# A change to a kernel

A Trainium2 kernel in raw Bass. Each change is traced through the code before it is run; then its result is given, and at the end why.

## The inputs

From the reference program:

~~~python
D_MODEL = 2048
BATCH = 1
SEQ = 512
DEPTH = 2
D_MIX = D_MODEL
N_GROUPS = 4
GROUP_W = D_MIX // N_GROUPS
ROPE_THETA = 500000.0
NORM_EPS = 1e-6
Q_BLOCK = 128
RW_HEAD = 64
RW_HEADS = GROUP_W // RW_HEAD
RW_DECAY_LORA = 32
RW_A_LORA = 32
RW_V_LORA = 32
RW_GN_EPS = 64e-5
RW_COLS = 3 * GROUP_W + RW_DECAY_LORA + RW_A_LORA
ML_HEADS = 4
ML_HEAD = GROUP_W // ML_HEADS
ML_CONV = 4
ML_CHUNK = 64
ML_COLS = 4 * GROUP_W + 2 * ML_HEADS
MLA_HEADS = 4
MLA_V = GROUP_W // MLA_HEADS
MLA_NOPE = 128
MLA_ROPE = 64
MLA_QK = MLA_NOPE + MLA_ROPE
MLA_Q_LORA = 384
MLA_KV_LORA = 256
MLA_COLS = MLA_Q_LORA + MLA_KV_LORA + MLA_ROPE
DA_HEADS = 4
DA_V = GROUP_W // DA_HEADS
DA_QK = DA_V // 2
DA_ROT = DA_QK // 4
DA_COLS = 3 * GROUP_W
IN_WIDTHS = (D_MIX, RW_COLS, ML_COLS, MLA_COLS, DA_COLS)
N_IN = sum(IN_WIDTHS)
kernel_name = 'hybrid_rwkv7_mlstm_mla_diffattn_parallel_heads'
~~~

The reference program's inputs, by name, type and shape:

~~~text
x: float32 [1, 512, 2048]
norm_g: float32 [2, 2048]
w_in: float32 [2, 2048, 7944]
w_out: float32 [2, 2048, 2048]
branch_beta: float32 [2, 4]
rw_mu: float32 [2, 1600]
rw_w0: float32 [2, 512]
rw_w_up: float32 [2, 32, 512]
rw_a0: float32 [2, 512]
rw_a_up: float32 [2, 32, 512]
rw_v0: float32 [1, 512]
rw_v_dn: float32 [1, 512, 32]
rw_v_up: float32 [1, 32, 512]
rw_k_k: float32 [2, 512]
rw_k_a: float32 [2, 512]
rw_r_k: float32 [2, 8, 64]
rw_ln_w: float32 [2, 512]
rw_ln_b: float32 [2, 512]
ml_conv_w: float32 [2, 4, 1024]
ml_conv_b: float32 [2, 1024]
ml_i_b: float32 [2, 4]
ml_f_b: float32 [2, 4]
ml_norm_g: float32 [2, 512]
mla_q_norm_g: float32 [2, 384]
mla_kv_norm_g: float32 [2, 256]
mla_w_q_b: float32 [2, 384, 768]
mla_w_kv_b: float32 [2, 256, 1024]
mla_q_g: float32 [2, 192]
mla_k_g: float32 [2, 192]
da_q_g: float32 [2, 64]
da_k_g: float32 [2, 64]
da_lq1: float32 [2, 64]
da_lk1: float32 [2, 64]
da_lq2: float32 [2, 64]
da_lk2: float32 [2, 64]
da_sub_g: float32 [2, 128]
~~~

## The kernel

This version passes the check below. Parts that the changes do not touch are left out, as marked.

~~~python
from contextlib import ExitStack
import math
import numpy as np
import concourse.bass as bass
from concourse import mybir
BF16 = mybir.dt.bfloat16
F32 = mybir.dt.float32
F32R = mybir.dt.float32r
ALU = mybir.AluOpType
ACT = mybir.ActivationFunctionType
AX = mybir.AxisListType.X
P = 128
D, T, DEPTH = 2048, 512, 2
NT = T // P
KT = D // P
G = 512
EPS = 1e-6
GN_EPS = 64e-5
HEADS = 4
RW_CHUNK = 64
NCH = T // RW_CHUNK
LEVELS = (2, 4, 8, 16, 32)
MASKED = -1e30
Z0 = 0
RW0 = D
RW_COLS = 3 * G + 64
# ... lines 27 to 29 left out
N_IN = DA0 + 3 * G
LANE = 32
PIECES = (
# ... lines 33 to 44 left out
NG = len(PIECES)
TOKEN_MAJOR = (G_MLV, G_DAV)
KV1, KPE_LORA, GATES = (4 * G_MISC + j for j in range(3))
STEPS = NG * KT
EARLY_K = 12
OUT_PARTS = ((0, EARLY_K), (EARLY_K, KT))
OUT = [(4 * q + c, c, k, k == k0, k == k1 - 1) for q, (k0, k1) in enumerate(OUT_PARTS) for c in range(4) for k in range(k0, k1)]
TAIL = 4 * (len(OUT_PARTS) - 1)
TAIL_K = KT - EARLY_K
EARLY = sum(q < TAIL for q, *_ in OUT)
ALL_STEPS = STEPS + len(OUT)
HI_FIRST, HI_LAST = 2 * KT, STEPS + EARLY + 4
N_RAW, N_SPLIT = 6, 4
SPLIT_AHEAD = STEPS + EARLY + 2
LOADED_AHEAD = SPLIT_AHEAD + N_RAW
Y_LOADS = STEPS - KT + 3 + N_RAW + N_SPLIT
def tiles_of(g):
    return 3 if g == G_MISC else 4
ROWS_OF_MEAN = (slice(0, 3), slice(3, 4))
PROJ_TILES = [(n, m) for n in range(STEPS) for m in range(tiles_of(n // KT))]
OUT_TILES = [(n, m) for n in range(STEPS, STEPS + EARLY) for m in range(4)]
FILL = dict(
    begin=4, la_first=36, la_sums=18, la_v=4, la_heads=(7, 7, 7, 7), la_qk=(17, 11, 13, 11),
    la_probs=(13, 13, 13, 13), la_turned=(3, 3, 3, 3), la_gate=(4, 4, 4, 4),
    rw_first=8, rw_lora=(10, 10, 10, 9), rw_factors=(31, 33, 33, 33), rw_turned=(3, 3, 3, 3), rw_v=(2, 2, 2, 2),
    rw_gram=(4, 4, 4, 4), rw_x=(2, 2, 2, 2), rw_level=(1, 1, 1, 1), rw_step=(1, 1, 1, 1), rw_levels=(1, 1, 1, 1),
    rw_pu=(2, 2, 2, 2), rw_local=(4, 4, 4, 4), rw_outer=(1, 1, 1, 1), rw_state=(1, 1, 1, 1), rw_state_last=(0, 0, 0, 0),
    rw_carried=(3, 3, 3, 3), rw_gate=(13, 14, 13, 12),
    ml_first=25, ml_qk=(19, 10, 10, 10), ml_s=(8, 7, 7, 6), ml_h=(14, 14, 13, 11), ml_gate=(7, 12, 12, 12),
    da_first=21, da_sums=(14, 10, 10, 10), da_scores=(6, 6, 6, 6), da_half=(12, 17, 15, 16), da_turned=(3, 3, 3, 3),
    da_osq=(3, 4, 3, 3), da_gate=(9, 10, 10, 10))
COLS, _at = {}, 0
for _name, _n in (("rw_mu", 13), ("rw_w0", 4), ("rw_a0", 4), ("rw_v0", 4), ("rw_k_k", 4), ("rw_k_a", 4),
                  ("rw_r_k", 4), ("rw_ln_w", 4), ("rw_ln_b", 4), ("ml_conv_w", 32), ("ml_conv_b", 8),
                  ("ml_norm_g", 4), ("mla_q_norm_g", 3), ("mla_kv_norm_g", 2), ("mla_q_g", 2),
                  ("mla_k_g", 2), ("da_q_g", 1), ("da_k_g", 1), ("da_q_g_swapped", 1), ("da_k_g_swapped", 1), ("da_sub_g", 1), ("norm_g", 16),
                  ("gate_bias", 1), ("lambdas", 4)):
    COLS[_name] = _at
    _at += _n
N_PAR = _at
CONST = {}
_at = 0
for _name, _n in (("ident", P), ("ones", P), ("bones", P), ("eps", 2),
                  ("mask_b", P), ("mask_k", P), ("levels", 5 * 64), ("level1", 64), ("reset", T),
                  ("eye64", 64), ("centre", P),
                  ("neg", P), ("rot_mla", 64), ("cos_mla", T), ("sin_mla", T),
                  ("cos_da", T), ("sin_da", T),
                  ("causal", P), ("sel_u", 4 * P), ("sel_f", 4 * P), ("sel_u4", 4)):
    CONST[_name] = (_at, _n)
    _at += _n
N_CONST = _at
ALWAYS = CONST["mask_b"][0]
RW_CONST = (ALWAYS, CONST["neg"][0])
LA_CONST = (CONST["rot_mla"][0], CONST["cos_da"][0])
DA_CONST = (CONST["cos_da"][0], CONST["causal"][0])
ML_CONST = (CONST["causal"][0], N_CONST)
SWAPPED = np.concatenate([np.arange(8, 16), np.arange(0, 8), np.arange(16, 64)])
def constants():
    c = np.zeros((P, N_CONST), np.float32)
    def put(name, a):
        c[:a.shape[0], CONST[name][0]:CONST[name][0] + a.shape[1]] = a
    r, q = np.arange(P)[:, None], np.arange(P)[None, :]
    put("ident", np.eye(P))
    put("ones", np.ones((P, P)))
    same = r // 64 == q // 64
    put("bones", same * 1.0)
    put("eps", np.tile(np.array([[EPS, GN_EPS]]), (P, 1)))
    s, t = r % 64, np.arange(64)[None, :]
    strict, incl = s < t, s <= t
    put("mask_b", np.concatenate([strict * 1.0, incl * -1.0], 1))
    put("mask_k", np.concatenate([strict * 1.0, incl * 1.0], 1))
    put("levels", np.concatenate([
        (s // (2 * b) == t // (2 * b)) & (s // b % 2 == 1) & (t // b % 2 == 0) for b in LEVELS], 1) * 1.0)
    put("level1", ((t == s + 1) & (s % 2 == 0)) * 1.0)
    put("reset", np.tile((np.arange(T) % RW_CHUNK != 0) * 1.0, (P, 1)))
    put("eye64", (r % 64 == np.arange(64)[None, :]) * 1.0)
    put("centre", np.eye(P) - same / 64.0)
    put("neg", (q > r) * MASKED)
    theta = np.float32(500000.0)
    def tables(rot):
        inv = theta ** (-np.arange(0, rot, 2, dtype=np.float32) / np.float32(rot))
        ang = np.arange(T, dtype=np.float32)[:, None] * inv[None, :]
        return np.cos(ang).T.astype(np.float32), np.sin(ang).T.astype(np.float32)
    cs, sn = tables(64)
    put("cos_mla", np.concatenate([cs, cs, cs, cs]))
    put("sin_mla", np.concatenate([sn, sn, sn, sn]))
    def rotation(n, half, block):
        m = np.zeros((n, n), np.float32)
        for b in range(0, n, block):
            for j in range(half):
                m[b + half + j, b + j] = -1.0
                m[b + j, b + half + j] = 1.0
        return m
    put("rot_mla", np.concatenate([rotation(64, 32, 64)] * 2))
    cs, sn = tables(16)
    cd, sd = np.ones((P, T), np.float32), np.zeros((P, T), np.float32)
# ... lines 141 to 154 left out
def parameters(given):
    table = np.zeros((P, DEPTH, N_PAR + 4), np.float32)
    def put(name, layer, values, at=0):
        first = COLS[name]
        table[at:at + values.shape[1], layer, first:first + values.shape[0]] = values.T
# ... lines 160 to 180 left out
def planned():
    left, plan = PROJ_TILES + OUT_TILES, {}
    def place(name, h=0, j=0, through=None):
        if through is None:
            n = FILL[name][h] if isinstance(FILL[name], tuple) else FILL[name]
        else:
            n = sum(step < (through + 1) * KT for step, _ in left)
        plan[name, h, j] = left[:n]
        del left[:n]
        assert name[:3] == "da_" or all(step < STEPS for step, _ in plan[name, h, j]), name
# ... lines 191 to 243 left out
PLAN = planned()
def tiles_before(g):
    return 4 * g - (g > G_MISC)
def out_end(q):
    return STEPS + sum(r <= q for r, *_ in OUT)
def z_tile(tile):
    return 4 * (G_Z_RW, G_Z_ML, G_Z_LA, G_Z_DA)[tile // 4] + tile % 4
def build(nc, a, out):
    with ExitStack() as ctx:
        def sb(name, shape, dt=F32):
            return ctx.enter_context(nc.sbuf_tensor(name, shape, dt))
        def sem(name):
            return ctx.enter_context(nc.semaphore(name))
# ... lines 257 to 269 left out
        ARENA = 24528
        arena = sb("arena", [P, ARENA])
        def carve(at, *shape):
            n = int(np.prod(shape))
            assert at + n <= ARENA, (at, n)
            v = arena[:, at:at + n]
            if len(shape) == 2:
                v = v.rearrange("p (a b) -> p a b", a=shape[0])
            if len(shape) == 3:
                v = v.rearrange("p (a b c) -> p a b c", a=shape[0], b=shape[1])
            return v
        class Region:
            def __init__(self, at=0):
                self.at = at
            def __call__(self, *shape):
                v = carve(self.at, *shape)
                self.at += int(np.prod(shape))
                return v
        def const(name, region=None, first=0):
            at, n = CONST[name]
            return (always if region is None else region)[:, at - first:at - first + n]
        ps_proj = ctx.enter_context(nc.psum_tensor("ps_proj", [P, 4, 512], F32))
        ps = ctx.enter_context(nc.psum_tensor("ps", [P, 4, 512], F32))
        p_dram = nc.dram_tensor("projected", (4 * NG, P, T), F32, kind="Internal").ap()
        y_hi_dram = nc.dram_tensor("gated_hi", (EARLY_K, P, T), F32, kind="Internal").ap()
        y_lo_dram = nc.dram_tensor("gated_lo", (EARLY_K, P, T), F32, kind="Internal").ap()
        x_dram = out[0].rearrange("(i p) d -> p i d", p=P)
        ident, ones, bones = const("ident"), const("ones"), const("bones")
        eps_col, gn_eps_col = const("eps")[:, 0:1], const("eps")[:, 1:2]
        x_tok = carve(ARENA - NT * D, NT, D)
        def col(name, j=0):
            return par[:, COLS[name] + j:COLS[name] + j + 1]
# ... lines 302 to 317 left out
        rg = Region()
        rw_const = rg(RW_CONST[1] - RW_CONST[0])
        rw_lora = rg(T + 1)
        rw_in = rg(2, T + 1)
        rw_v = rg(4, T + 1)
# ... lines 323 to 327 left out
        rw_ar = rg(NT, 2, P)
        rw_beta, rw_kappa = rg(T), rg(T)
        rw_bn_at = rg.at
        rw_bn, rw_kt = rg(T), rg(T)
        rw_bonus = rg(T)
        rw_abv = rg(NT, 2, P)
        rw_bnT, rw_ktT, rw_vT = rg(NT, P), rg(NT, P), rg(NT, P)
        rw_gb, rw_gk = rg(8, P), rg(8, P)
        rw_wup, rw_vup = rg(G), rg(G)
        rw_vdn = rg(4, 32)
        rw_z, rw_yo = rg(T), rg(T)
        rw_wl = rg(NCH)
        ml_early = rg.at
        r2 = Region(reused)
        rw_xt, rw_x, rw_y, rw_pu = r2(8, 64), r2(8, 64), r2(8, 64), r2(8, P)
        assert r2.at <= reused + 3 * T + 5 * T
        rw_gt = rw_beta.rearrange("p (c k) -> p c k", c=NCH)
        rw_wli = rw_kappa.rearrange("p (c k) -> p c k", c=NCH)
        rw_st = carve(rw_bn_at, NCH + 1, 64)
        rw_yl, rw_e, rw_vd = rw_kf, rw_w, rw_d
        y_parts = ps[:, 2:4, 256:512].rearrange("p c (i t) -> p c i t", i=NT)
        mask_b = const("mask_b", rw_const, RW_CONST[0])
        mask_k = const("mask_k", rw_const, RW_CONST[0])
        levels = const("levels", rw_const, RW_CONST[0])
        level1 = const("level1", rw_const, RW_CONST[0])
        reset = const("reset", rw_const, RW_CONST[0])
        eye64 = const("eye64", rw_const, RW_CONST[0])
        centre = const("centre", rw_const, RW_CONST[0])
        rg = Region()
        la_const = rg(LA_CONST[1] - LA_CONST[0])
        la_in = rg(5, T)
        la_pe = rg(T)
        la_p_at = rg.at
        la_sq = rg(5, T)
        la_p = carve(la_p_at, NT, T)
        la_wq, la_wq_pe = rg(3, G), rg(3, 256)
        la_wkv = rg(2, 1024)
        la_rs_at = rg.at
        la_rs = rg(2, T)
        la_rsk, la_rq = carve(la_rs_at, T), carve(la_rs_at + T, NT)
# ... lines 368 to 379 left out
        rg = Region()
# ... lines 381 to 399 left out
        rg = Region()
# ... lines 401 to 467 left out
        s_rw_factors = sem("rw_factors")
        s_rw_turned = sem("rw_turned")
        s_rw_turned_copied = sem("rw_turned_copied")
        s_rw_bonus_ready = sem("rw_bonus_ready")
        s_rw_v_turned = sem("rw_v_turned")
        s_rw_v_copied = sem("rw_v_copied")
# ... lines 474 to 559 left out
        def steps_of_weights():
            for g, pieces in enumerate(PIECES):
                for k in range(KT):
                    yield "w_in", k, pieces
            for _, c, k, *_ in OUT:
                yield "w_out", k, [(c * G, G)]
# ... lines 566 to 571 left out
        for layer in range(DEPTH + 1):
# ... lines 573 to 580 left out
            with nc.Block() as block:
# ... lines 582 to 608 left out
                def _(pool):
                    for at_all in range(tail_base + SPLIT_AHEAD if tail else 0, split_to):
# ... lines 611 to 617 left out
                        if HI_FIRST <= n < HI_LAST:
                            nc.gpsimd.tensor_scalar(hi, src, 1.0, None, ALU.mult).then_inc(s_hi_split, 1)
                            pool.wait_ge(s_hi_split, of * (HI_LAST - HI_FIRST) + n - HI_FIRST + 1)
                        else:
# ... lines 622 to 629 left out
                def _(pe):
# ... lines 631 to 660 left out
                    def out_product(n, i, bank):
                        _, _, k, first, last_k = OUT[n - STEPS]
                        w1, w2 = w_hi[:, n % N_SPLIT, :], w_lo[:, n % N_SPLIT, :]
                        y1, y2 = h_hi[:, k, i * P:(i + 1) * P], h_lo[:, k, i * P:(i + 1) * P]
                        for j, (lhsT, rhs) in enumerate(((y1, w1), (y1, w2), (y2, w1))):
                            last = mm(bank[:, i, :], lhsT, rhs, start=(first and j == 0),
                                      stop=(last_k and j == 2))
                        if i == 3:
                            last.then_inc(s_split_used, 1)
                        elif last_k:
                            last.then_inc(s_out_done, 1)
                    def out_early(n, i):
                        q, c, k, first, _ = OUT[n - STEPS]
                        if i == 0:
                            pe.wait_ge(s_raw_split, base + n + 1)
                            if c == 0:
                                pe.wait_ge(s_y_loaded[k // 3], 32)
                        if first:
                            if q:
                                pe.wait_ge(s_out_added, tail * 16 + 4 * (q - 1) + i + 1)
                            elif i == 0:
                                pe.wait_ge(s_proj_copied, tiles_before(NG))
                        out_product(n, i, ps_proj)
                    def fill(name, h=0, j=0):
                        for n, m in PLAN[name, h, j]:
                            (project if n < STEPS else out_early)(n, m)
# ... lines 687 to 748 left out
                    def turn_probs(n, probs, pt, v, h, name):
                        for j in range(NT):
                            for i in range(j, NT):
                                last = turn(ps[:, j, i * P:(i + 1) * P], probs[:, i, j * P:(j + 1) * P], ident)
                        last.then_inc(s_probs_turned, 1)
                        fill(name, h)
                        pe.wait_ge(s_probs_t_copied, NT * (n + 1))
                        for j in range(NT):
                            last = mm(ps[:, 0, j * P:T], v[:, j, h * P:(h + 1) * P], pt[:, j, j * P:T],
                                      start=(j == 0), stop=(j == NT - 1))
                        last.then_inc(s_pv_done, 1)
# ... lines 760 to 814 left out
                    for hp in range(4):
# ... lines 816 to 818 left out
                        mm(ps[:, 0, :], rw_wup[0:32, cols], rw_lora[0:32, 1:T + 1], start=True, stop=True)
                        last = mm(ps[:, 1, :], rw_wup[32:64, cols], rw_lora[32:64, 1:T + 1], start=True, stop=True)
                        if mixes_v:
                            last = mm(ps[:, 2, :], rw_vup[64:96, cols], rw_vd[64:96, :], start=True, stop=True)
                        last.then_inc(s_rw_lora_mm, 1)
                        fill("rw_lora", hp)
                        pe.wait_ge(s_rw_kk_sq, hp + 1)
                        mm(ps[:, 3, :], bones, rw_sq, start=True, stop=True).then_inc(s_rw_kk_sum, 1)
                        fill("rw_factors", hp)
                        pe.wait_ge(s_rw_factors, hp + 1)
                        for i in range(NT):
                            turn(ps[:, 0, i * P:(i + 1) * P], rw_ar[:, i, 0, :], ident)
                            turn(ps[:, 1, i * P:(i + 1) * P], rw_bn[:, i * P:(i + 1) * P], ident)
                            turn(ps[:, 2, i * P:(i + 1) * P], rw_kt[:, i * P:(i + 1) * P], ident)
                        mm(ps[:, 3, :], bones, rw_sq, start=True, stop=True).then_inc(s_rw_turned, 1)
                        fill("rw_turned", hp)
                        pe.wait_ge(s_rw_turned_copied, 3 * hp + 1)
                        for i in range(NT):
                            last = mm(ps[:, 0, i * P:(i + 1) * P], rw_v[:, hp, 1 + i * P:1 + (i + 1) * P], centre,
                                      start=True, stop=True)
                        last.then_inc(s_rw_v_turned, 1)
                        fill("rw_v", hp)
                        pe.wait_ge(s_rw_v_copied, hp + 1)
                        halves = (slice(0, 64), slice(64, P))
                        for f, factor in enumerate((rw_beta, rw_kappa)):
                            if f:
                                pe.wait_ge(s_rw_bonus_ready, hp + 1)
                            for i in range(NT):
                                for c, chunk in enumerate(halves):
                                    for h, half in enumerate(halves):
                                        last = mm(ps[chunk, 2 * f + h, i * P:(i + 1) * P],
                                                  factor[half, i * P + 64 * c:i * P + 64 * c + 64],
                                                  rw_ar[half, i, :, chunk], start=True, stop=True)
                            last.then_inc(s_rw_gram, 1)
                        fill("rw_gram", hp)
                        pe.wait_ge(s_rw_xt_first, hp + 1)
                        swapped = ((halves[0], halves[1]), (halves[1], halves[0]))
                        for i in range(NT):
                            for q in halves:
                                mm(ps[q, 0, i * 64:(i + 1) * 64], rw_xt[q, i, :], ident[q, q], start=True, stop=True)
                        for i in range(NT):
                            for q in halves:
# ... lines 861 to 1056 left out
                def _(act):
                    counts = [0]
                    def link(ins):
                        counts[0] += 1
                        ins.then_inc(s_act_order, 1)
                        act.wait_ge(s_act_order, counts[0])
                    def evacuate(g, m):
# ... lines 1064 to 1067 left out
                        if g == G_DAV:
                            nc.scalar.activation(da_v[:, m, :], ps_proj[:, m, :], ACT.Copy).then_inc(s_proj_copied, 1)
                            return
                        if g:
                            act.wait_ge(s_stored[m], 16 * (g - (m == 3 and g > G_MISC)))
                        rows = 2 * LANE if g == G_MISC and m == 2 else P
                        nc.scalar.activation(stage[0:rows, m, :], ps_proj[0:rows, m, :], ACT.Copy).then_inc(s_proj_copied, 1)
                        act.wait_ge(s_proj_copied, tiles_before(g) + m + 1)
                        act.dma_start(p_dram[4 * g + m, 0:rows], stage[0:rows, m, :]).then_inc(s_stored[m], 16)
                    def high_part(at_all):
                        act.wait_ge(s_raw_loaded[at_all % N_RAW], raw_target[at_all])
                        if at_all >= N_SPLIT:
                            act.wait_ge(s_split_used, at_all - N_SPLIT + 1)
                        width = widths[at_all]
                        nc.scalar.activation(w_hi[:, at_all % N_SPLIT, 0:width], raw[:, at_all % N_RAW, 0:width], ACT.Copy
                                             ).then_inc(s_hi_by_act, 1)
                    def fill(name, h=0, j=0):
                        for n, m in PLAN[name, h, j]:
                            if n < STEPS and n % KT == KT - 1:
                                evacuate(n // KT, m)
                            if m == tiles_of(n // KT if n < STEPS else 0) - 1 and n + N_SPLIT < HI_FIRST:
                                high_part(base + n + N_SPLIT)
                    def wait_stored(g):
                        for m in range(4):
                            act.wait_ge(s_stored[m], 16 * (g + 1 - (m == 3 and g >= G_MISC)))
                    def load_z(tile, z):
                        act.dma_start(z, p_dram[z_tile(tile)]).then_inc(s_z_loaded, 16)
                    def tanh_z(n, z, e):
                        act.wait_ge(s_z_loaded, 16 * (n + 1))
                        if n % 4 and n < EARLY_K:
                            act.wait_ge(s_y_kept, 32 * n)
                        nc.scalar.activation(e, z, ACT.Tanh, scale=0.5).then_inc(s_z_tanh, 1)
                    def keep_y(n, tile, yo, z, e):
                        act.wait_ge(s_y_ready, n + 1)
                        if n % 4 < 3:
                            load_z(tile + 1, z)
                        act.wait_ge(s_y_halves, n + 1)
                        act.dma_start(y_hi_dram[tile], e).then_inc(s_y_kept, 16)
                        act.dma_start(y_lo_dram[tile], yo).then_inc(s_y_kept, 16)
                    def rstd(dst, src, n, eps):
                        link(nc.scalar.activation(dst, src, ACT.Ln, scale=1.0 / n, bias=eps))
                        return nc.scalar.activation(dst, dst, ACT.Exp, scale=-0.5)
                    if not tail:
                        act.dma_start(always[:], a["const"][:, 0:ALWAYS]).then_inc(s_setup, 16)
                        act.dma_start(neg_f32, a["const"][:, CONST["neg"][0]:CONST["neg"][0] + P]).then_inc(s_setup, 16)
                        act.dma_start(par_all[:], a["params"]).then_inc(s_params_loaded, 16)
                    squares = [0]
                    def square_x(i, c, n):
                        squares[0] += 1
                        nc.scalar.activation(x_junk[:, 0:n], x_tok[:, i, c * n:(c + 1) * n], ACT.Square,
                                             accum_out=ms_parts[:, i, c:c + 1]).then_inc(s_x_squared, 1)
                        act.wait_ge(s_x_squared, squares[0])
                    def root_of_mean(n, tiles):
                        act.wait_ge(s_x_squares, n + 1)
                        nc.scalar.activation(rs_x[:, tiles], ms[:, tiles], ACT.Sqrt, scale=1.0 / D, bias=EPS).then_inc(s_x_mean, 1)
                    def copy_mean(n, tiles):
                        cols = slice(tiles.start * P, tiles.stop * P)
                        act.wait_ge(s_rs_mm, n + 1)
                        nc.scalar.activation(rs_b[:, cols], ps_proj[:, n, cols], ACT.Copy).then_inc(s_rs_ready, 1)
                    def keep_x(c, tiles=slice(0, NT)):
                        act.wait_ge(s_out_added, 4 * c + tiles.stop)
                        act.dma_start(x_dram[:, tiles, c * G:(c + 1) * G], x_tok[:, tiles, c * G:(c + 1) * G]
                                      ).then_inc(s_out_kept, 16)
# ... lines 1131 to 1168 left out
                    for k in range(KT):
                        if tail and k == N_SPLIT:
                            keep_x(3)
                        act.wait_ge(s_h_scaled, k + 1)
                        nc.scalar.activation(h_hi[:, k, :], h_whole[:, k % 4, :], ACT.Copy).then_inc(s_h_hi_ready, 1)
                        if not tail and k + 1 < N_SPLIT:
                            high_part(base + k + 1)
                        if k > 3:
                            fill("begin", 0, k)
                    act.dma_start(la_const, a["const"][:, LA_CONST[0]:LA_CONST[1]]).then_inc(s_la_loaded, 16)
                    for k in range(3):
                        by_head = a["mla_w_q_b"][layer, k * P:(k + 1) * P, :].rearrange("p (h c) -> p h c", h=HEADS)
# ... lines 1181 to 1199 left out
                    for i in range(NT):
                        act.wait_ge(s_la_v_mm, i + 1)
                        nc.scalar.activation(la_v[:, i, :], ps[:, i, :], ACT.Copy).then_inc(s_la_v_copied, 1)
                    fill("la_v")
                    def copy_turned(n, pt, name):
                        act.wait_ge(s_probs_turned, n + 1)
                        for j in range(NT):
                            nc.scalar.activation(pt[:, j, j * P:T], ps[:, j, j * P:T], ACT.Copy).then_inc(s_probs_t_copied, 1)
                        fill(name, n % HEADS)
                    for h in range(HEADS):
# ... lines 1210 to 1215 left out
                        if h % 2 == 0:
                            link(nc.scalar.activation(la_qp, ps[:, 1, :], ACT.Copy, scale=col("mla_q_g", 1)))
                        nc.scalar.activation(la_k, ps[:, 2, :], ACT.Copy, scale=col("mla_k_g")).then_inc(s_la_heads_copied, 1)
                        fill("la_heads", h)
                        act.wait_ge(s_la_sums, h + 2)
# ... lines 1221 to 1238 left out
                    act.wait_ge(s_y_kept, 32 * 4)
                    act.dma_start(rw_const, a["const"][:, RW_CONST[0]:RW_CONST[1]]).then_inc(s_rw_first_loaded, 16)
                    act.dma_start(rw_wup[0:32, :], a["rw_w_up"][layer]).then_inc(s_rw_first_loaded, 16)
                    act.dma_start(rw_wup[32:64, :], a["rw_a_up"][layer]).then_inc(s_rw_first_loaded, 16)
                    if mixes_v:
                        act.dma_start(rw_vup[64:96, :], a["rw_v_up"][layer - 1]).then_inc(s_rw_first_loaded, 16)
                        act.dma_start(rw_vdn, a["rw_v_dn"][layer - 1].rearrange("(k p) r -> p k r", p=P)).then_inc(s_rw_first_loaded, 16)
                    act.dma_start(ml_const, a["const"][:, ML_CONST[0]:ML_CONST[1]]).then_inc(s_ml_gate_loaded, 16)
                    act.wait_ge(s_ml_gate_cleared, 1)
                    by_lane = p_dram[GATES, 0:2 * LANE].rearrange("(j r) t -> r j t", j=2)
# ... lines 1249 to 1251 left out
                    wait_stored(G_V)
                    act.dma_start(rw_lora[0:64, 1:T + 1], p_dram[KPE_LORA, 64:P]).then_inc(s_rw_first_loaded, 16)
                    act.dma_start(rw_v[:, 0:2, 1:T + 1], p_dram[4 * G_V:4 * G_V + 2].rearrange("j p t -> p j t")).then_inc(s_rw_first_loaded, 16)
                    act.dma_start(rw_v[:, 2:4, 1:T + 1], p_dram[4 * G_V + 2:4 * G_V + 4].rearrange("j p t -> p j t")).then_inc(s_rw_first_loaded, 16)
                    act.wait_ge(s_ml_gate_abs, 1)
                    link(nc.scalar.activation(ml_sg[32:36, :], ml_sg[32:36, :], ACT.Exp, scale=-1.0))
                    nc.scalar.activation(ml_sg[32:36, :], ml_sg[32:36, :], ACT.Ln, bias=1.0).then_inc(s_ml_gate_log, 1)
                    act.wait_ge(s_rw_shifted, 1)
                    nc.scalar.activation(rw_lora[0:32, 1:T + 1], rw_lora[0:32, 1:T + 1], ACT.Tanh).then_inc(s_rw_lora_tanh, 1)
                    fill("to_k")
                    wait_stored(G_K)
# ... lines 1263 to 1267 left out
                    for hp in range(4):
# ... lines 1269 to 1283 left out
                        nc.scalar.activation(rw_nr, ps[:, 3, :], ACT.Sqrt).then_inc(s_rw_kk_root, 1)
                        fill("rw_factors", hp)
                        act.wait_ge(s_rw_turned, hp + 1)
                        if hp < 3:
                            act.dma_start(rw_in[:, 0, 1:T + 1], p_dram[4 * G_R + hp + 1]).then_inc(s_rw_rk_loaded, 16)
                            act.dma_start(rw_in[:, 1, 1:T + 1], p_dram[4 * G_K + hp + 1]).then_inc(s_rw_rk_loaded, 16)
                        turned_ar = ps[:, 0, :].rearrange("p (i h k) -> p i h k", i=NT, h=2)
                        link(nc.scalar.activation(rw_abv[:, :, 0, 0:64], turned_ar[:, :, 0, :], ACT.Copy))
                        link(nc.scalar.activation(rw_abv[0:64, :, 1, 0:64], turned_ar[64:P, :, 1, :], ACT.Copy))
                        nc.scalar.activation(rw_abv[64:P, :, 1, 0:64], turned_ar[0:64, :, 1, :], ACT.Copy).then_inc(s_rw_turned_copied, 1)
                        nc.scalar.activation(rw_bnT, ps[:, 1, :].rearrange("p (i c) -> p i c", i=NT), ACT.Copy).then_inc(s_rw_turned_copied, 1)
                        nc.scalar.activation(rw_ktT, ps[:, 2, :].rearrange("p (i c) -> p i c", i=NT), ACT.Copy).then_inc(s_rw_turned_copied, 1)
                        fill("rw_turned", hp)
                        act.wait_ge(s_rw_v_turned, hp + 1)
                        nc.scalar.activation(rw_vT, ps[:, 0, :].rearrange("p (i c) -> p i c", i=NT), ACT.Copy).then_inc(s_rw_v_copied, 1)
                        fill("rw_v", hp)
                        fill("rw_gram", hp)
                        act.wait_ge(s_rw_xt_turned, hp + 1)
                        for h in range(2):
                            nc.scalar.activation(rw_x[:, 4 * h:4 * h + 4, :], ps[:, h, 0:256].rearrange("p (i c) -> p i c", i=NT), ACT.Copy).then_inc(s_rw_x_ready, 1)
                        act.wait_ge(s_rw_x_first, hp + 1)
                        for h in range(2):
                            nc.scalar.activation(rw_abv[:, :, h, 64:P], ps[:, 2 + h, 256 * h:256 * h + 256].rearrange("p (i c) -> p i c", i=NT), ACT.Copy).then_inc(s_rw_x_ready, 1)
                        nc.scalar.activation(rw_xt[:, 4:8, :], ps[:, 3, 0:256].rearrange("p (i c) -> p i c", i=NT), ACT.Copy).then_inc(s_rw_x_ready, 1)
                        fill("rw_x", hp)
                        n_levels = len(LEVELS)
                        for lv in range(n_levels):
                            if lv:
                                act.wait_ge(s_rw_xt_mm, n_levels * hp + lv)
                                xt = rw_xt.rearrange("p (h i) c -> p h (i c)", h=2)
                                nc.scalar.activation(xt, ps[:, 2:4, 0:256], ACT.Copy).then_inc(s_rw_xt_stepped, 1)
                            fill("rw_level", hp, lv)
                            if lv < n_levels - 1:
                                fill("rw_step", hp, lv)
                        fill("rw_levels", hp)
                        act.wait_ge(s_rw_pu_mm, hp + 1)
                        nc.scalar.activation(rw_pu[:, 0:4, :], ps[:, 0, :].rearrange("p (i c) -> p i c", i=NT), ACT.Copy).then_inc(s_rw_pu_ready, 1)
                        fill("rw_pu", hp)
                        fill("rw_outer", hp)
                        act.wait_ge(s_rw_local, hp + 1)
                        for q in range(2):
                            nc.scalar.activation(rw_st[:, 1 + q:NCH + 1:2, :], ps[:, q, :].rearrange("p (i s c) -> p i s c", i=NT, s=2)[:, :, 1, :], ACT.Copy).then_inc(s_rw_h_copied, 1)
                        fill("rw_local", hp)
                        for c in range(1, NCH - 1):
# ... lines 1328 to 1346 left out
                    def load_ml_qk(h):
                        act.dma_start(ml_in[:, 0, 3:T + 3], p_dram[4 * G_MLQ + h]).then_inc(s_ml_qk_loaded, 16)
                        act.dma_start(ml_in[:, 1, 3:T + 3], p_dram[4 * G_MLK + h]).then_inc(s_ml_qk_loaded, 16)
                    def load_ml_o(h):
                        act.dma_start(ml_o, p_dram[4 * G_MLO + h]).then_inc(s_ml_o_loaded, 16)
# ... lines 1352 to 1384 left out
                    def load_da_qk(h):
                        act.dma_start(da_in[:, 0, :], p_dram[4 * G_DAQ + h]).then_inc(s_da_loaded, 16)
                        act.dma_start(da_in[:, 1, :], p_dram[4 * G_DAK + h]).then_inc(s_da_loaded, 16)
                    def load_da_swapped(h):
                        for b in (0, 64):
                            for to, of in ((b, b + 8), (b + 8, b)):
                                act.dma_start(da_sw[to:to + 8], p_dram[4 * G_DAQ + h:4 * G_DAK + h + 1:4, of:of + 8].rearrange("s p t -> p s t")
                                              ).then_inc(s_da_swapped, 16)
                    def square_qk(h):
                        act.wait_ge(s_da_loaded, 32 * (h + 1))
                        link(nc.scalar.activation(da_sq, da_in, ACT.Square))
                        link(nc.scalar.activation(da_g[:, 0, :], da_in[:, 0, :], ACT.Copy, scale=col("da_q_g")))
                        nc.scalar.activation(da_g[:, 1, :], da_in[:, 1, :], ACT.Copy, scale=col("da_k_g")).then_inc(s_da_squared, 1)
                        if h < HEADS - 1:
                            act.wait_ge(s_da_squared, h + 1)
                            load_da_qk(h + 1)
                    fill("to_dak")
                    wait_stored(G_DAK)
                    load_da_qk(0)
                    act.dma_start(da_const, a["const"][:, DA_CONST[0]:DA_CONST[1]]).then_inc(s_da_first_loaded, 16)
                    act.dma_start(x_tok, x_dram if tail else a["x"][0].rearrange("(i p) d -> p i d", p=P)
                                  ).then_inc(s_x_prefetched, 16)
# ... lines 1407 to 1444 left out
                def _(dve):
                    counts = [0]
                    v = nc.vector
                    def link(ins):
                        counts[0] += 1
                        ins.then_inc(s_dve_order, 1)
                        dve.wait_ge(s_dve_order, counts[0])
                    MUL, ADD, SUB, MAX, MIN = ALU.mult, ALU.add, ALU.subtract, ALU.max, ALU.min
# ... lines 1453 to 1465 left out
                    def add_tile(q, i, bank):
                        if i < 3:
                            dve.wait_ge(s_out_done, (3 * (q - TAIL) if q >= TAIL else 12 * tail + 3 * q) + i + 1)
                        else:
                            dve.wait_ge(s_split_used, (tail_base if q >= TAIL else base) + out_end(q))
                        part = x_tok[:, i, (q % 4) * G:(q % 4 + 1) * G]
                        v.tensor_tensor(part, part, bank[:, i, :], ADD).then_inc(s_out_added, 1)
                    if not tail:
                        dve.wait_ge(s_setup, 32)
                        v.tensor_copy(mask_ident, ident).then_inc(s_masks_ready, 1)
                        v.tensor_copy(neg, neg_f32).then_inc(s_masks_ready, 1)
                        dve.wait_ge(s_masks_ready, 2)
# ... lines 1478 to 1489 left out
                    def inverse_root(n, tiles):
                        n_tiles = tiles.stop - tiles.start
                        dve.wait_ge(s_x_squared, 12 + tiles.stop if tail else 2 * tiles.stop)
                        v.tensor_reduce(ms[:, tiles], ms_parts[:, tiles, 0:pieces_of_x], AX, ADD).then_inc(s_x_squares, 1)
                        dve.wait_ge(s_x_mean, n + 1)
                        link(v.reciprocal(rs_x[:, tiles], rs_x[:, tiles]))
                        v.tensor_tensor(rs_diag[:, tiles, :], ident[:, None, :].to_broadcast([P, n_tiles, P]), rs_x[:, tiles, None].to_broadcast([P, n_tiles, P]), MUL).then_inc(s_rs_diag, 1)
                    if tail:
                        for c in range(3):
# ... lines 1499 to 1508 left out
                    def scale_h(k):
                        dve.wait_ge(s_x_turned, k + 1)
                        if k >= 4:
                            dve.wait_ge(s_h_split, k - 3)
                        v.scalar_tensor_tensor(out=h_whole[:, k % 4, :], in0=ps[:, k % 4, :], scalar=col("norm_g", k), in1=rs_b, op0=MUL, op1=MUL).then_inc(s_h_scaled, 1)
# ... lines 1514 to 1521 left out
                    link(v.tensor_tensor(la_sq, la_in, la_in, MUL))
                    v.tensor_scalar(la_peg, la_pe, col("mla_k_g", 1), None, MUL).then_inc(s_la_squared, 1)
                    link(v.scalar_tensor_tensor(out=la_pesq, in0=la_pe, scalar=0.5, in1=la_pe, op0=MUL, op1=MUL))
                    dve.wait_ge(s_la_rs_ready, 1)
# ... lines 1526 to 1534 left out
                    def row_maxima(mx, banks, scales):
                        for b, i in banks:
                            link(v.tensor_reduce(mx[:, b:b + 1], ps[:, b, 0:(i + 1) * P], AX, MAX))
                        return v.scalar_tensor_tensor(out=mx, in0=mx, scalar=-1.0, in1=scales, op0=MUL, op1=MUL)
# ... lines 1539 to 1567 left out
                    def shift(x, mu, rows_=slice(0, P)):
                        link(v.tensor_tensor(rw_d[rows_, :], x[rows_, 0:T], x[rows_, 1:T + 1], SUB))
                        return v.scalar_tensor_tensor(out=x[rows_, 1:T + 1], in0=rw_d[rows_, :],
                                                      scalar=mu[rows_, :], in1=x[rows_, 1:T + 1], op0=MUL, op1=ADD)
# ... lines 1572 to 1584 left out
                    dve.wait_ge(s_rw_first_loaded, 16 * rw_loads)
                    shift(rw_lora, col("rw_mu", 12), slice(0, 64)).then_inc(s_rw_shifted, 1)
                    dve.wait_ge(s_rw_shifted, 1)
                    for j in range(4):
# ... lines 1589 to 1595 left out
                    for hp in range(4):
# ... lines 1597 to 1624 left out
                        link(v.tensor_tensor(rw_ar[:, :, 0, :], rw_wm.rearrange(by_tile, i=NT), rw_kk.rearrange(by_tile, i=NT), MUL))
                        link(v.tensor_tensor(rw_ar[:, :, 1, :], rw_w.rearrange(by_tile, i=NT), r.rearrange(by_tile, i=NT), MUL))
                        link(v.scalar_tensor_tensor(out=rw_beta, in0=rate, scalar=1.0, in1=rw_kk, op0=ADD, op1=MUL))
                        link(v.scalar_tensor_tensor(out=rw_beta, in0=rw_beta, scalar=0.5, in1=rw_wi, op0=MUL, op1=MUL))
                        link(v.tensor_tensor(rw_kappa, rw_kf, rw_wi, MUL))
                        by_chunk = "p (c t) -> p c t"
                        link(v.tensor_copy(rw_wl, rw_w.rearrange(by_chunk, c=NCH)[:, :, 63]))
                        last_w = rw_wl[:, :, None].to_broadcast([P, NCH, 64])
                        link(v.scalar_tensor_tensor(out=rw_bn.rearrange(by_chunk, c=NCH), in0=rw_beta.rearrange(by_chunk, c=NCH), scalar=-1.0, in1=last_w, op0=MUL, op1=MUL))
                        v.tensor_tensor(rw_kt.rearrange(by_chunk, c=NCH), rw_kappa.rearrange(by_chunk, c=NCH), last_w, MUL).then_inc(s_rw_factors, 1)
                        dve.wait_ge(s_rw_turned, hp + 1)
                        v.tensor_tensor(rw_bonus, ps[:, 3, :], vv, MUL).then_inc(s_rw_bonus_ready, 1)
                        by_chunk_rows = "p (i c) -> p i c"
                        for f, (dst, mask) in enumerate(((rw_gb, mask_b), (rw_gk, mask_k))):
                            dve.wait_ge(s_rw_gram, 2 * hp + f + 1)
                            for h in range(2):
                                ins = v.tensor_tensor(dst[:, 4 * h:4 * h + 4, :], ps[:, 2 * f + h, :].rearrange(by_chunk_rows, i=NT), mask[:, None, :].to_broadcast([P, NT, P]), MUL)
                                if f and h:
                                    ins.then_inc(s_rw_gram_masked, 1)
                                else:
                                    link(ins)
                            if f == 0:
                                link(v.tensor_tensor(rw_xt, rw_gb[:, :, 0:64], level1[:, None, :].to_broadcast([P, 8, 64]), MUL))
                                v.tensor_tensor(rw_xt, eye64[:, None, :].to_broadcast([P, 8, 64]), rw_xt, SUB).then_inc(s_rw_xt_first, 1)
                        n_levels = len(LEVELS)
                        for lv in range(n_levels):
                            level_mask = levels[:, lv * 64:(lv + 1) * 64]
                            dve.wait_ge(s_rw_levelled, n_levels * hp + lv + 1)
                            by_head = "p (h i) c -> p h i c"
                            v.tensor_tensor(rw_y.rearrange(by_head, h=2), ps[:, 0:2, 0:256].rearrange("p h (i c) -> p h i c", i=NT), level_mask[:, None, None, :].to_broadcast([P, 2, NT, 64]), MUL).then_inc(s_rw_level_masked, 1)
                            if lv < n_levels - 1:
                                dve.wait_ge(s_rw_x_mm, (n_levels - 1) * hp + lv + 1)
# ... lines 1657 to 1693 left out
                    def convolve(h):
                        dve.wait_ge(s_ml_qk_loaded, 32 * (h + 1))
                        for s, n in ((0, h), (1, 4 + h)):
                            link(v.tensor_scalar(ml_acc[:, s, :], ml_in[:, s, 3:T + 3], col("ml_conv_w", 24 + n), col("ml_conv_b", n), MUL, ADD))
                            for tap in (2, 1, 0):
                                ins = v.scalar_tensor_tensor(out=ml_acc[:, s, :], in0=ml_in[:, s, tap:tap + T], scalar=col("ml_conv_w", 8 * tap + n), in1=ml_acc[:, s, :], op0=MUL, op1=ADD)
                                if s and not tap:
                                    ins.then_inc(s_ml_conv, 1)
                                else:
                                    link(ins)
# ... lines 1704 to 1738 left out
                    def split_y(k, y):
                        link(v.tensor_copy(h_hi[:, k, :], y))
                        v.tensor_tensor(h_lo[:, k, :], y, h_hi[:, k, :].bitcast(F32), SUB).then_inc(s_y_split, 1)
                    def fill(name, h=0, j=0):
                        for n, i in PLAN[name, h, j]:
                            if n >= STEPS:
                                q, _, _, _, last_k = OUT[n - STEPS]
                                if last_k:
                                    if q == 0 and i == 0:
                                        dve.wait_ge(s_x_prefetched, 16)
                                    add_tile(q, i, ps_proj)
# ... lines 1750 to 1793 left out
_INS = ["x", "w_in", "w_out", "rw_w_up", "rw_a_up", "rw_v_dn", "rw_v_up", "mla_w_q_b", "mla_w_kv_b"]
_OUT = ((1, T, D), "float32")
def kernel(**inputs):
# ... lines 1797 to 1803 left out
    for name, a in given.items():
        arrays[f"in_{name}_dram"] = a
        args[name] = nc.dram_tensor(f"in_{name}_dram", a.shape, mybir.dt.from_np(a.dtype), kind="ExternalInput").ap()
    out = nc.dram_tensor("out_0_dram", _OUT[0], mybir.dt.from_np(np.dtype(_OUT[1])), kind="ExternalOutput").ap()
# ... lines 1808 to 1811 left out
~~~

## The check

Each version is built for the chip and then run in the instruction-level simulator with its race detector on. The run must end, and the outputs must be finite and agree with the reference within bounds. A version can fail by a data race, a semaphore race, a deadlock, NaN or inf, wrong values, a read of memory that it has not written, or a refusal by the build. The simulator fills memory that was never written with NaN and refuses most reads of bytes that still belong to an earlier tile.

## Change 1, to the kernel above

~~~diff
--- before.py
+++ after.py
@@ -66,7 +66,7 @@
 FILL = dict(
     begin=4, la_first=36, la_sums=18, la_v=4, la_heads=(7, 7, 7, 7), la_qk=(17, 11, 13, 11),
     la_probs=(13, 13, 13, 13), la_turned=(3, 3, 3, 3), la_gate=(4, 4, 4, 4),
-    rw_first=8, rw_lora=(10, 10, 10, 9), rw_factors=(31, 33, 33, 33), rw_turned=(3, 3, 3, 3), rw_v=(2, 2, 2, 2),
+    rw_first=8, rw_lora=(10, 10, 10, 9), rw_factors=(31, 33, 33, 33), rw_turned=(3, 3, 3, 3), rw_v=(4, 4, 4, 4),
     rw_gram=(4, 4, 4, 4), rw_x=(2, 2, 2, 2), rw_level=(1, 1, 1, 1), rw_step=(1, 1, 1, 1), rw_levels=(1, 1, 1, 1),
     rw_pu=(2, 2, 2, 2), rw_local=(4, 4, 4, 4), rw_outer=(1, 1, 1, 1), rw_state=(1, 1, 1, 1), rw_state_last=(0, 0, 0, 0),
     rw_carried=(3, 3, 3, 3), rw_gate=(13, 14, 13, 12),
@@ -86,7 +86,7 @@
 _at = 0
 for _name, _n in (("ident", P), ("ones", P), ("bones", P), ("eps", 2),
                   ("mask_b", P), ("mask_k", P), ("levels", 5 * 64), ("level1", 64), ("reset", T),
-                  ("eye64", 64), ("centre", P),
+                  ("eye64", 64),
                   ("neg", P), ("rot_mla", 64), ("cos_mla", T), ("sin_mla", T),
                   ("cos_da", T), ("sin_da", T),
                   ("causal", P), ("sel_u", 4 * P), ("sel_f", 4 * P), ("sel_u4", 4)):
@@ -118,7 +118,6 @@
     put("level1", ((t == s + 1) & (s % 2 == 0)) * 1.0)
     put("reset", np.tile((np.arange(T) % RW_CHUNK != 0) * 1.0, (P, 1)))
     put("eye64", (r % 64 == np.arange(64)[None, :]) * 1.0)
-    put("centre", np.eye(P) - same / 64.0)
     put("neg", (q > r) * MASKED)
     theta = np.float32(500000.0)
     def tables(rot):
@@ -337,6 +336,7 @@
         rw_vdn = rg(4, 32)
         rw_z, rw_yo = rg(T), rg(T)
         rw_wl = rg(NCH)
+        rw_vmean = rg(NT, 2)
         ml_early = rg.at
         r2 = Region(reused)
         rw_xt, rw_x, rw_y, rw_pu = r2(8, 64), r2(8, 64), r2(8, 64), r2(8, P)
@@ -352,7 +352,6 @@
         level1 = const("level1", rw_const, RW_CONST[0])
         reset = const("reset", rw_const, RW_CONST[0])
         eye64 = const("eye64", rw_const, RW_CONST[0])
-        centre = const("centre", rw_const, RW_CONST[0])
         rg = Region()
         la_const = rg(LA_CONST[1] - LA_CONST[0])
         la_in = rg(5, T)
@@ -834,8 +833,7 @@
                         fill("rw_turned", hp)
                         pe.wait_ge(s_rw_turned_copied, 3 * hp + 1)
                         for i in range(NT):
-                            last = mm(ps[:, 0, i * P:(i + 1) * P], rw_v[:, hp, 1 + i * P:1 + (i + 1) * P], centre,
-                                      start=True, stop=True)
+                            last = turn(ps[:, 0, i * P:(i + 1) * P], rw_v[:, hp, 1 + i * P:1 + (i + 1) * P], ident)
                         last.then_inc(s_rw_v_turned, 1)
                         fill("rw_v", hp)
                         pe.wait_ge(s_rw_v_copied, hp + 1)
@@ -1294,8 +1292,6 @@
                         nc.scalar.activation(rw_bnT, ps[:, 1, :].rearrange("p (i c) -> p i c", i=NT), ACT.Copy).then_inc(s_rw_turned_copied, 1)
                         nc.scalar.activation(rw_ktT, ps[:, 2, :].rearrange("p (i c) -> p i c", i=NT), ACT.Copy).then_inc(s_rw_turned_copied, 1)
                         fill("rw_turned", hp)
-                        act.wait_ge(s_rw_v_turned, hp + 1)
-                        nc.scalar.activation(rw_vT, ps[:, 0, :].rearrange("p (i c) -> p i c", i=NT), ACT.Copy).then_inc(s_rw_v_copied, 1)
                         fill("rw_v", hp)
                         fill("rw_gram", hp)
                         act.wait_ge(s_rw_xt_turned, hp + 1)
@@ -1634,6 +1630,11 @@
                         v.tensor_tensor(rw_kt.rearrange(by_chunk, c=NCH), rw_kappa.rearrange(by_chunk, c=NCH), last_w, MUL).then_inc(s_rw_factors, 1)
                         dve.wait_ge(s_rw_turned, hp + 1)
                         v.tensor_tensor(rw_bonus, ps[:, 3, :], vv, MUL).then_inc(s_rw_bonus_ready, 1)
+                        dve.wait_ge(s_rw_v_turned, hp + 1)
+                        v_turned = ps[:, 0, :].rearrange("p (i h c) -> p i h c", i=NT, h=2)
+                        link(v.tensor_reduce(rw_vmean, v_turned, AX, ADD))
+                        v.scalar_tensor_tensor(out=rw_vT.rearrange("p i (h c) -> p i h c", h=2), in0=rw_vmean[:, :, :, None].to_broadcast([P, NT, 2, 64]),
+                                               scalar=-1.0 / 64, in1=v_turned, op0=MUL, op1=ADD).then_inc(s_rw_v_copied, 1)
                         by_chunk_rows = "p (i c) -> p i c"
                         for f, (dst, mask) in enumerate(((rw_gb, mask_b), (rw_gk, mask_k))):
                             dve.wait_ge(s_rw_gram, 2 * hp + f + 1)
~~~

### Trace

1. Hunks in order.
- `FILL`: `rw_v` goes from 2 to 4 tiles per head pair; this feeds `planned` and the fills of PE and ACT.
- Constant table: `centre`, 128 columns, leaves `CONST`. `RW_CONST` shrinks by 128 and later offsets drop by 128.
- `constants()`: the `put("centre", ...)` goes.
- Regions: `rw_vmean = rg(NT, 2)`, 8 columns, before `ml_early`; the `centre` view goes.
- PE: four matmuls against `centre` into `ps[:, 0, :]` become four `turn` calls with `ident`; semaphore `s_rw_v_turned`.
- ACT: the wait on `s_rw_v_turned` and the copy of bank 0 to `rw_vT` with its `s_rw_v_copied` increment go.
- DVE: a wait on `s_rw_v_turned`, a reduce of bank 0 into `rw_vmean`, and a `scalar_tensor_tensor` into `rw_vT` with the `s_rw_v_copied` increment come in.

2. Fill. Each head pair takes 2 more tiles, 8 in all. PE, ACT and DVE walk the same `PLAN[name, h, j]`, so a moved group boundary moves on every engine. Entries placed with `through` take whatever remains up to a group. Most of `planned`, and the end of its accounting, is left out, so whether an assert fires there cannot be settled. Nothing printed points to it.

3. Constants. Is `centre` still read anywhere printed? Its only uses were the `put`, the view and the PE operand, and all three are gone. `RW_CONST = (ALWAYS, CONST["neg"][0])` still starts at `mask_b` and now ends after `eye64`. `const(name, region, first)` subtracts the same base, so `mask_b` through `eye64` keep their places in `rw_const`. `neg` is loaded from `CONST["neg"][0]`, which moves along with the table. These views stay consistent.

4. Space. The RW region loses 128 columns and gains 8, so `ml_early` falls by 120 fp32 columns. `rw_vmean` lies between `rw_wl` and `ml_early`, outside the `reused` area that `r2` carves up. The first access of `rw_vmean` is the reduce that writes it; the next instruction reads it after `link` waits on `s_dve_order`. On the next head pair the reduce rewrites it from the same engine, with many linked waits in between. It holds no unwritten bytes.

5. Arithmetic. Before, row t, column m of bank 0 was the sum over k of v[k,t] times (I - same/64)[k,m]: v minus its mean over the 64 channels of its head. Now `turn` gives v transposed. The view `"p (i h c) -> p i h c"` with i=4, h=2 gives [128,4,2,64]; the reduce over X gives [128,4,2], matching `rg(NT, 2)`. Then -1/64 times the sum, plus v, lands in `rw_vT` at (i, h, c). The values agree.

6. Operands. `rw_vmean` is an SBUF broadcast and `v_turned` is the only PSUM tensor input, within the PSUM page's limit of one for VectorE. The reduce reads one bank. `ident` is 128 by 128 and `rw_v[:, hp, 1 + i*P : ...]` is 128 by 128, the same form as the neighbouring turns. The first input and output both start at partition 0. Nothing illegal appears.

7. Bank 0 with its new reader. PE waits `s_rw_turned_copied` at 3*hp+1, after ACT's three linked copies out of bank 0, then turns into bank 0. DVE waits `s_rw_v_turned` at hp+1, reads twice, and increments `s_rw_v_copied`. PE waits for hp+1 before the gram matmuls. With hp=0 the values are 1, 1, 1; with hp=3 they are 10, 4, 4. Bank 0 is guarded in both directions. The old `rw_vT` contents were read by PE matmuls of the previous pair, and the TensorE page has matmuls complete in program order, so `s_rw_v_turned` covers them.

8. Is there a cycle? DVE waits for `s_rw_v_turned`; PE reaches it after ACT's first turned copy; ACT's copies need only `s_rw_turned` from PE. `s_rw_bonus_ready` is incremented before the new wait. No printed edge returns to the waiting DVE. The contents of `project` are left out, but the printed DVE fill serves only out tiles.

9. What did the removed ACT block carry? Before, ACT issued in order: the `rw_abv` copies (count 3*hp+1), `rw_bnT` from `ps[:, 1, :]` (3*hp+2), `rw_ktT` from `ps[:, 2, :]` (3*hp+3), then `rw_vT` with `s_rw_v_copied`. ACT is a strict FIFO, so PE's `pe.wait_ge(s_rw_v_copied, hp + 1)` also told PE that the reads of banks 1 and 2 were over. Now that increment comes from DVE. Does DVE learn of ACT's copies? Between `s_rw_factors` and the increment, DVE waits only on `s_rw_turned` and `s_rw_v_turned`, both from PE. PE itself knows only 3*hp+1.

10. Follow hp=0. PE waits for turned_copied >= 1, turns v, fills 4 tiles, and waits for v_copied >= 1. DVE may deliver that while ACT is still in the `rw_bnT` copy or has not begun `rw_ktT`. PE then runs gram f=0, where `ps[chunk, 2 * f + h, ...]` at h=1 is bank 1: it writes the bytes ACT reads for `rw_bnT`. With f=1, h=0 it writes bank 2, read for `rw_ktT`; the wait before that is `s_rw_bonus_ready`, a DVE increment issued even earlier. No wait for 2 or 3 stands in the printed PE run up to gram. The same holds at hp=3 with 10 known and 11 and 12 unknown.

11. Could `fill("rw_v", hp)` close it through `project`? A PE tile opening a group might wait on `s_proj_copied`, and ACT evacuates in fills issued after the `rw_ktT` copy. That can happen only where a group boundary falls near these four tiles. A four-tile group spans 64 tiles, and the printed RW fills consume roughly 90 per head pair, so boundaries shift by nearly 30 from pair to pair and cannot land there for all four. High parts by ACT stop at `HI_FIRST` = 32 steps, before this section; those of this section come from `pool`. So for at least some head pair no edge remains.

12. Later uses of `rw_bnT` and `rw_ktT` by PE follow further ACT increments such as `s_rw_x_ready`, so the SBUF side looks ordered. The loss is in PSUM banks 1 and 2.

13. Weighing. Arithmetic, shapes, bank 0 and constants hold. The missing order between ACT's reads of banks 1 and 2 and PE's gram writes is structural, whether or not timing makes them collide. The slower DVE pass may keep the values right in a run, but a race detector should still report it. The forecast is a data race, met first at the RW section's gram matmuls.

Verdict before the run: it fails with a data race (chance of passing: 10 in 100).

### Result

The version failed with a data race.

~~~text
PsumBankConflict: PSUM bank conflict (core 0): PE WRITE(ps) and the earlier Activation READ(ps) both use PSUM bank 5, partitions 0-31, and nothing orders them: the earlier instruction is Activation instruction #237 and engine PE is only synchronized with Activation instructions through #236.
Prior Instruction I-9220 : ACT Activation out=[dt.float32@arena_set+16071:[[24528, 128], [1, 512]]] in=[dt.float32@ps_set+512:[[2048, 128], [1, 512]], 0, 1, 0] func=ActivationFunctionType.Copy  update:S[rw_turned_copied]++1
Current Instruction I-3971 :  PE Matmult out=[dt.float32@ps_set+512:[[2048, 64], [1, 128]]] in=[dt.float32@arena_set+1581255:[[24528, 64], [128, 2], [1, 64]], dt.float32@arena_set+1582279:[[24528, 64], [1, 64]]] start_tensor_calc=True stop_tensor_calc=True tile_size=(64, 64) tile_position=(64, 0) 
~~~

## Trying a fix

Step 10 found this fault. Activation #237 is the `rw_bnT` copy (`rw_turned_copied`), reading `ps_set+512`, bank 1 of `ps`. The PE Matmult is gram f=0, i=0, c=0, h=1. PE knows only #236. A repair can supply count 3*hp+3 before gram, covering bank 2 too.

~~~diff
--- before.py
+++ after.py
@@ -838,4 +838,5 @@
                         fill("rw_v", hp)
                         pe.wait_ge(s_rw_v_copied, hp + 1)
+                        pe.wait_ge(s_rw_turned_copied, 3 * hp + 3)
                         halves = (slice(0, 64), slice(64, P))
                         for f, factor in enumerate((rw_beta, rw_kappa)):
~~~

ACT makes three increments of `s_rw_turned_copied` per head pair, so 3*hp+3 covers the reads of banks 1 and 2. The copies come before ACT's `fill("rw_turned", hp)` and need only `s_rw_turned`, so no cycle arises. The next pair's increments follow a later PE increment, so the count is safe. The residual risk is a left-out user of `rw_vT`, or of the moved `ml_early` bytes, that the first fault hid; it weighs little. Chance of passing: 85 in 100.

The patched version passed the check.

The run confirms that PE now waits for both ACT copies before gram; it was not run on a chip. The patch cures the fault and keeps the whole change. One wait guards both banks, so the f=0 matmuls also wait for the `rw_ktT` copy, which only f=1 needs: that overlap is given up. Raising the earlier wait from `3 * hp + 1` would also serve, but would hold back the v turns too.

## Why change 1 failed

The deciding rule is that PSUM must be guarded by semaphore per bank and quadrant; it comes from the Trainium skill's PSUM page and from the message. Before the change, ACT raised `s_rw_v_copied` after both copies in its in-order queue, so one wait on PE protected banks 1 and 2 as well as bank 0. By that page hardware does not arbitrate: an overlap raises `PSUM_COLLISION` and can corrupt reads, and a PE write landing first would spoil `rw_bnT`. A chip run could be harmed; not run.

The trace in hindsight. The forecast was right. Steps 9 and 10 decided it.

Step 7 is false in "ACT's three linked copies": two go through `link`, and the third carries the `s_rw_turned_copied` increment. Step 9 is false in "DVE waits only on `s_rw_turned` and `s_rw_v_turned`, both from PE": `link` on the reduce also waits on `s_dve_order`, DVE's own semaphore, which gives no order with ACT.

Steps 2, 11 and part of 8 leaned on `planned`, mostly left out, and on `project`, left out; the message settles that no fill supplied the edge where it fired. The bank 2 clash was not reported, and no run tested it alone; the wait for 3*hp+3 covers it too. The patched version's pass answers the doubts on the plan, operands and arithmetic in the simulator.

To carry over. When the work that raises a semaphore moves to another engine, list every earlier read and write on the old engine that the wait also covered through queue order. Check that the waiting engine is still ordered after each, by that wait or another, before it makes a conflicting access to the same bytes or, in PSUM, any access to the same bank and quadrant.
